# A change to a kernel

A Trainium2 kernel in raw Bass. Each change is traced through the code before it is run; then its result is given, and at the end why.

## The inputs

From the reference program:

~~~python
D_MODEL = 1024
BATCH = 1
SEQ = 512
DEPTH = 1
DIFF_HEADS = 4
DIFF_QK_DIM = 64
DIFF_V_DIM = 2 * DIFF_QK_DIM
DIFF_WIDTH = DIFF_HEADS * DIFF_V_DIM
MOBA_HEADS = 8
MOBA_HEAD_DIM = 64
MOBA_WIDTH = MOBA_HEADS * MOBA_HEAD_DIM
MOBA_BLOCK = 256
MOBA_TOPK = 3
MOBA_Q_CHUNK = 16
MIX_WIDTH = DIFF_WIDTH + MOBA_WIDTH
IN_WIDTH = 4 * DIFF_WIDTH + 4 * MOBA_WIDTH
N_BUCKETS = 32
MAX_DISTANCE = 128
N_BIAS_HEADS = DIFF_HEADS + MOBA_HEADS
Q_BLOCK = 128
NORM_EPS = 1e-6
SUBLN_EPS = 1e-5
NEG = -1e30
kernel_name = "hymba_diff_moba_hybrid"
_drawn_inputs = setup_inputs
def setup_inputs(seed: int = 0) -> dict:
    key = jax.random.key(seed)
    ks = jax.random.split(key, 8)
    x = jax.random.normal(ks[0], (BATCH, SEQ, D_MODEL), jnp.float32)
    norm_pre_g = 1.0 + 0.02 * jax.random.normal(ks[1], (DEPTH, D_MODEL), jnp.float32)
    w_in = jax.random.normal(ks[2], (DEPTH, D_MODEL, IN_WIDTH), jnp.float32) * D_MODEL ** -0.5
    diff_lambda = 0.1 * jax.random.normal(ks[3], (DEPTH, 4, DIFF_QK_DIM), jnp.float32)
    diff_subln_g = 1.0 + 0.02 * jax.random.normal(ks[4], (DEPTH, DIFF_V_DIM), jnp.float32)
    w_out = jax.random.normal(ks[5], (DEPTH, MIX_WIDTH, D_MODEL), jnp.float32) * MIX_WIDTH ** -0.5
    norm_post_g = 1.0 + 0.02 * jax.random.normal(ks[6], (DEPTH, D_MODEL), jnp.float32)
    rel_bias = 0.2 * jax.random.normal(ks[7], (N_BUCKETS, N_BIAS_HEADS), jnp.float32)
    return {"x": x, "norm_pre_g": norm_pre_g, "w_in": w_in, "diff_lambda": diff_lambda,
            "diff_subln_g": diff_subln_g, "w_out": w_out, "norm_post_g": norm_post_g,
            "rel_bias": rel_bias}
def setup_inputs(seed=0):
    import zlib
    import numpy as np
    out = dict(_drawn_inputs(seed))
    spreads = {}
    factors = {'diff_lambda': 8.0, 'diff_subln_g': 4.119, 'norm_post_g': 3.88}
    for name, (base, spread) in spreads.items():
        noise = np.random.default_rng([zlib.crc32(name.encode()), seed]).standard_normal(out[name].shape)
        drawn = base * np.exp(spread * noise) if base else spread * noise
        out[name] = __import__('jax').numpy.asarray(drawn.astype(out[name].dtype))
    for name, factor in factors.items():
        out[name] = (out[name] * factor).astype(out[name].dtype)
    return out
~~~

## The kernel

This version passes the check below.

~~~python
import math
from contextlib import ExitStack
import concourse.bass as bass
from concourse import mybir
def bass_hymba_diff_moba_layer(
    nc: bass.Bass,
    x: bass.AP,
    norm_pre_g: bass.AP,
    w_in: bass.AP,
    diff_lambda: bass.AP,
    diff_subln_g: bass.AP,
    w_out: bass.AP,
    norm_post_g: bass.AP,
    rel_bias: bass.AP,
    out: bass.AP,
):
    fp32 = mybir.dt.float32
    fp16 = mybir.dt.float16
    ALU = mybir.AluOpType
    ACT = mybir.ActivationFunctionType
    P = 128
    SEQ, DM = x.shape[1], x.shape[2]
    TILES = SEQ // P
    KT = DM // P
    WIDTH = SEQ
    DH = 64
    CHUNKS = WIDTH // P
    DIFF_HEADS = 4
    HEADS = rel_bias.shape[1]
    BUCKETS = rel_bias.shape[0]
    MAX_DISTANCE = 128
    NORM_EPS, SUBLN_EPS = 1e-6, 1e-5
    LAMBDA_INIT = 0.8 - 0.6 * math.exp(-0.3 * 0)
    MASKED = -3e38
    W_SCALE = 64.0
    Q_SCALE = DH ** -0.5 / W_SCALE
    U_SCALE = 1.0 / W_SCALE
    ROOT_MEAN = DM ** -0.5
    GATE_SCALE = 2.0 * W_SCALE
    D = WIDTH
    GROUPS = [("v", 0, 2 * D), ("q", 0, 0), ("k", 0, D), ("v", 1, 6 * D), ("k", 1, 5 * D), ("q", 1, 4 * D),
              ("g", 1, 7 * D), ("g", 0, 3 * D)]
    IN_UNITS = len(GROUPS) * TILES
    Y_UNITS = 2 * TILES
    UNITS = IN_UNITS + Y_UNITS
    QUARTERS = 4 * (len(GROUPS) + 2)
    DOWN = list(range(TILES - 1, -1, -1))
    def unit_of(u):
        if u >= IN_UNITS:
            y = u - IN_UNITS
            return "y", y % 2, DOWN[y // 2], len(GROUPS) + y % 2
        kind, region, _ = GROUPS[u // TILES]
        i = u % TILES
        return kind, region, DOWN[i] if kind == "g" else i, u // TILES
    UNIT = {unit_of(u)[:3]: u for u in range(UNITS)}
    STEPS = [(r, t, c) for r in range(2) for t in DOWN for c in range(CHUNKS)]
    NSTEP = len(STEPS)
    SLOTS = NSTEP + 2
    HALF = NSTEP // 2
    FIRST_UNITS = 3 * TILES
    shares = [(2, 1)] * HALF + [(2, 2)] * (HALF // 2) + [(1, 1)] * (HALF // 2) + [(2, 2), (0, 2)]
    quarters = iter((u, q) for u in range(FIRST_UNITS, UNITS) for q in range(4))
    FILL = [tuple([next(quarters) for _ in range(n)] for n in share) for share in shares]
    FILL_END = [[u for part in FILL[j] for u, q in part if q == 3] for j in range(SLOTS)]
    WARM_UP = (10, 8)
    FILL_LAST = list(quarters)
    LAST_UNITS = [u for u, q in FILL_LAST if q == 3]
    SPLIT_AHEAD = 4
    SPLIT_IN_SLOT = [[FIRST_UNITS + SPLIT_AHEAD + j] if FIRST_UNITS + SPLIT_AHEAD + j < QUARTERS else []
                     for j in range(SLOTS)]
    AT_HALF = {HALF + 4 * (i + 1) + 2 + half: (DOWN[i], half) for i in range(TILES - 1) for half in range(2)}
    AT_ORDER = [(t, half) for t in DOWN for half in range(2)]
    def at_bank(t, half):
        return ((2 * TILES - 1 - t) + (half if t == 0 else 0)) % 2
    POST_SLOT = {STEPS[i][:2]: i + 2 for i in range(NSTEP) if i % 4 == 3}
    PT_ORDER_X = [("x", 0, 0), ("x", 0, 1), ("x", 2, 0)]
    SCORE_USES_X = 2
    PT_ORDER = list(PT_ORDER_X)
    for j in range(SLOTS):
        if 1 <= j <= NSTEP:
            PT_ORDER.append(("p", j - 1))
    PT_USE = {k: n for n, k in enumerate(PT_ORDER)}
    X_USES = len(PT_ORDER_X)
    X_PARTS = [2] + [1] * (TILES - 1)
    def x_count(t, part=0):
        return sum(X_PARTS[:t]) + part + 1
    def pt_use(*key):
        return PT_USE[key] - X_USES
    x_v = x[0].rearrange("(t p) d -> t p d", p=P)
    out_v = out[0].rearrange("(t p) d -> t p d", p=P)
    w_in_v = w_in[0].rearrange("(k p) n -> p k n", p=P)
    w_out_v = w_out[0].rearrange("(k p) n -> p k n", p=P)
    ROW = SEQ + P
    bias_rows = nc.dram_tensor("bias_rows", (HEADS, ROW), fp32, kind="Internal")
    strip_view = bass.AP(tensor=bias_rows, offset=0, ap=[[1, P], [ROW, HEADS], [1, SEQ]])
    def first_distance(b):
        exact = BUCKETS // 2
        if b <= exact:
            return b
        return next(n for n in range(exact, SEQ + 1)
                    if n == SEQ or min(exact + int(math.log(n / exact) / math.log(MAX_DISTANCE / exact)
                                                   * (BUCKETS - exact)), BUCKETS - 1) >= b)
    ctx = ExitStack()
    with ctx:
        def sb(name, shape, dt=fp32):
            return ctx.enter_context(nc.sbuf_tensor(name, shape, dt))
        def sem(name):
            return ctx.enter_context(nc.semaphore(name))
        arena = sb("arena", [P, 4 * DM])
        x_sb = arena[:, :].rearrange("p (t d) -> p t d", t=TILES)
        neglog = arena[:, 0:2 * DM].rearrange("p (b m n) -> p b m n", b=2, m=2)
        probs = arena[:, 2 * DM:4 * DM].rearrange("p (b m n) -> p b m n", b=2, m=2)
        area = sb("area", [P, 4 * DM])
        ht = area[:, :].bitcast(fp16).rearrange("p (h k s) -> p h k s", h=2, k=KT)
        y_sb = area[:, 2 * DM:4 * DM].rearrange("p (b d) -> p b d", b=2)
        stage = sb("stage", [P, 4, 2 * WIDTH])
        w_hi = sb("w_hi", [P, 3, KT, WIDTH], fp16)
        w_lo = sb("w_lo", [P, 3, KT, WIDTH], fp16)
        q_hi = sb("q_hi", [P, 2 * CHUNKS, SEQ], fp16)
        q_lo = sb("q_lo", [P, 2 * CHUNKS, SEQ], fp16)
        at_hi = q_hi[:, 0:CHUNKS, :].rearrange("p c (e s) -> p (c e) s", s=P).rearrange("p (b e) s -> p b e s", b=2)
        at_lo = q_lo[:, 0:CHUNKS, :].rearrange("p c (e s) -> p (c e) s", s=P).rearrange("p (b e) s -> p b e s", b=2)
        k_hi = sb("k_hi", [P, 2 * CHUNKS, SEQ], fp16)
        k_lo = sb("k_lo", [P, 2 * CHUNKS, SEQ], fp16)
        v_hi = sb("v_hi", [P, TILES, 2 * WIDTH], fp16)
        v_lo = sb("v_lo", [P, TILES, 2 * WIDTH], fp16)
        gates = sb("gates", [P, 2, TILES, WIDTH])
        strips = sb("strips", [P, HEADS, SEQ])
        pt_hi = sb("pt_hi", [P, 2, 2, SEQ], fp16)
        pt_lo = sb("pt_lo", [P, 2, 2, SEQ], fp16)
        g_row = sb("g_row", [P, DM])
        subln = sb("subln", [P, 2 * DH])
        tanh_sb = sb("tanh_sb", [P, 2, WIDTH])
        heads_out = sb("heads_out", [P, WIDTH])
        junk = sb("junk", [P, DM], fp16)
        ident = sb("ident", [P, P])
        negmax = sb("negmax", [P, NSTEP, 2])
        sums = sb("sums", [P, NSTEP, 2])
        rsums = sb("rsums", [P, NSTEP, 2])
        ratio = sb("ratio", [P, HALF])
        lam_in = sb("lam_in", [P, 4, DH])
        lam_junk = sb("lam_junk", [P, 2, DH])
        lam_dot = sb("lam_dot", [P, 2])
        lam_exp = sb("lam_exp", [P, 2])
        neglam = sb("neglam", [P, 1])
        minus_half = sb("minus_half", [P, 4])
        x_sq = sb("x_sq", [P, TILES])
        x_ms = sb("x_ms", [P, TILES])
        x_rstd = sb("x_rstd", [P, TILES])
        sub_sq = sb("sub_sq", [P, TILES, DIFF_HEADS])
        sub_ms = sb("sub_ms", [P, TILES, DIFF_HEADS])
        sub_rstd = sb("sub_rstd", [P, TILES, DIFF_HEADS])
        y_sq = sb("y_sq", [P, TILES, 2])
        y_part = sb("y_part", [P, TILES])
        y_ms = sb("y_ms", [P, TILES])
        y_rstd = sb("y_rstd", [P, TILES])
        row_sb = tanh_sb[0:HEADS, :, :].rearrange("p b n -> p (b n)")[:, 0:ROW]
        rel_t = tanh_sb[0:HEADS, :, :].rearrange("p b n -> p (b n)")[:, ROW:ROW + BUCKETS]
        unit_ps = ctx.enter_context(nc.psum_tensor("unit_ps", [P, 2, 512], fp32))
        score_ps = ctx.enter_context(nc.psum_tensor("score_ps", [P, 2, 512], fp32))
        pt_ps = ctx.enter_context(nc.psum_tensor("pt_ps", [P, 2, 512], fp32))
        o_ps = ctx.enter_context(nc.psum_tensor("o_ps", [P, 2, 512], fp32))
        xt_banks = [pt_ps, score_ps]
        def x_part(t, part):
            n = KT // X_PARTS[t]
            banks = xt_banks[t % 2][:, part:part + 2 // X_PARTS[t], :]
            return (ht[:, :, part * n:(part + 1) * n, t * P:(t + 1) * P],
                    banks.rearrange("p b (k s) -> p (b k) s", s=P))
        x_loaded = [sem(f"x_loaded{t}") for t in range(TILES)]
        gpre_loaded = sem("gpre_loaded")
        gpost_loaded = sem("gpost_loaded")
        small_loaded = sem("small_loaded")
        rel_loaded = sem("rel_loaded")
        rows_stored = sem("rows_stored")
        strips_loaded = sem("strips_loaded")
        w_loaded = [sem(f"w_loaded{i}") for i in range(4)]
        xres_loaded = sem("xres_loaded")
        stored = [sem(f"stored{i}") for i in range(2)]
        stored_last = sem("stored_last")
        split_hi = sem("split_hi")
        split_lo = sem("split_lo")
        consts_ready = sem("consts_ready")
        ident_zero = sem("ident_zero")
        x_squared = sem("x_squared")
        x_mean = sem("x_mean")
        x_rstd_ready = sem("x_rstd_ready")
        xs_ready = sem("xs_ready")
        ht_hi_ready = sem("ht_hi_ready")
        ht_ready = sem("ht_ready")
        unit_done = sem("unit_done")
        unit_read = sem("unit_read")
        unit_freed = sem("unit_freed")
        row_built = sem("row_built")
        row_masked = sem("row_masked")
        lam_dots = sem("lam_dots")
        lam_exps = sem("lam_exps")
        lam_ready = sem("lam_ready")
        score_ready = sem("score_ready")
        logits_ready = sem("logits_ready")
        exp_done = sem("exp_done")
        rsum_ready = sem("rsum_ready")
        ratio_ready = sem("ratio_ready")
        combined = sem("combined")
        pt_ready = sem("pt_ready")
        pt_read = sem("pt_read")
        pt_freed = sem("pt_freed")
        values_done = sem("values_done")
        o_freed = sem("o_freed")
        sub_squared = sem("sub_squared")
        sub_mean = sem("sub_mean")
        sub_rstd_ready = sem("sub_rstd_ready")
        sub_scaled = sem("sub_scaled")
        gate_silu = sem("gate_silu")
        diff_gated = sem("diff_gated")
        gated = sem("gated")
        at_turned = sem("at_turned")
        at_read = sem("at_read")
        at_ready = sem("at_ready")
        y_weighted = sem("y_weighted")
        y_squared = sem("y_squared")
        y_part_ready = sem("y_part_ready")
        y_mean = sem("y_mean")
        y_rstd_ready = sem("y_rstd_ready")
        y_ready = sem("y_ready")
        diff_normed = sem("diff_normed")
        block = ctx.enter_context(nc.Block())
        @block.sync
        def _(sp):
            def load_quarter(n):
                if n >= 4:
                    sp.wait_ge(split_lo, n - 3)
                g, k = n // 4, 2 * (n % 4)
                if g < len(GROUPS):
                    col = GROUPS[g][2]
                    src = w_in_v[:, k:k + 2, col:col + WIDTH]
                else:
                    col = (g - len(GROUPS)) * WIDTH
                    src = w_out_v[:, k:k + 2, col:col + WIDTH]
                sp.dma_start(stage[:, n % 4, :].rearrange("p (k n) -> p k n", k=2), src)\
                    .then_inc(w_loaded[n % 4], 16)
            def load_x(t):
                sp.dma_start(x_sb[:, t, :], x_v[t]).then_inc(x_loaded[t], 16)
            load_x(0)
            sp.dma_start(g_row[:, :], norm_pre_g[0].partition_broadcast(P)).then_inc(gpre_loaded, 16)
            load_quarter(0)
            load_quarter(1)
            load_x(1)
            load_quarter(2)
            load_quarter(3)
            load_x(2)
            load_x(3)
            with nc.allow_non_contiguous_dma(reason="32 x 12 table, transposed once"):
                sp.dma_start(rel_t, rel_bias.rearrange("b h -> h b")).then_inc(rel_loaded, 16)
            sp.dma_start(lam_in[:, :, :], diff_lambda[0].partition_broadcast(P)).then_inc(small_loaded, 16)
            sp.dma_start(subln[:, :], diff_subln_g[0].partition_broadcast(P)).then_inc(small_loaded, 16)
            for n in range(4, 8):
                load_quarter(n)
            sp.wait_ge(row_built, 1)
            sp.dma_start(bias_rows.ap(), row_sb).then_inc(rows_stored, 16)
            load_quarter(8)
            sp.wait_ge(rows_stored, 16)
            sp.dma_start(strips[:, :, :], strip_view).then_inc(strips_loaded, 16)
            sp.wait_ge(xs_ready, x_count(TILES - 1))
            sp.dma_start(g_row[:, :], norm_post_g[0].partition_broadcast(P)).then_inc(gpost_loaded, 16)
            for n in range(9, QUARTERS):
                load_quarter(n)
            sp.wait_ge(split_lo, QUARTERS)
            sp.dma_start(stage[:, :, :], x[0].rearrange("(t p) d -> p t d", p=P)).then_inc(xres_loaded, 16)
            for i, t in enumerate(DOWN[:-1]):
                sp.wait_ge(y_ready, i + 1)
                sp.dma_start(out_v[t], y_sb[:, t % 2, :]).then_inc(stored[t % 2], 16)
            for half in range(2):
                cols = slice(half * WIDTH, (half + 1) * WIDTH)
                sp.wait_ge(y_ready, TILES + half)
                sp.dma_start(out_v[0][:, cols], y_sb[:, 0, cols]).then_inc(stored_last, 16)
            sp.wait_ge(stored[0], 16)
            sp.wait_ge(stored[1], 16 * 2)
            sp.wait_ge(stored_last, 16 * 2)
        @block.gpsimd
        def _(pool):
            nc.gpsimd.memset(ident[:, :], 0.0).then_inc(ident_zero, 1)
            nc.gpsimd.memset(minus_half[:, :], -0.5).then_inc(consts_ready, 1)
            pool.wait_ge(ident_zero, 1)
            nc.gpsimd.affine_select(out=ident[:, :], in_=ident[:, :], compare_op=ALU.not_equal, fill=1.0,
                                    base=0, pattern=[[-1, P]], channel_multiplier=1).then_inc(consts_ready, 1)
            pool.wait_ge(consts_ready, 2)
            for t in range(TILES):
                pool.wait_ge(x_squared, t + 1)
                nc.gpsimd.tensor_scalar(x_ms[:, t:t + 1], x_sq[:, t:t + 1], NORM_EPS, 1.0,
                                        ALU.add, ALU.mult).then_inc(x_mean, 1)
                pool.wait_ge(x_mean, t + 1)
                nc.gpsimd.tensor_tensor(x_rstd[:, t:t + 1], x_ms[:, t:t + 1], minus_half[:, 0:1],
                                        ALU.pow).then_inc(x_rstd_ready, 1)
            nc.gpsimd.memset(row_sb[:, 0:P - 1], MASKED).then_inc(row_masked, 1)
            pool.wait_ge(rel_loaded, 16)
            for b in range(BUCKETS):
                lo = first_distance(b)
                hi = first_distance(b + 1) if b + 1 < BUCKETS else SEQ + 1
                last = nc.gpsimd.tensor_copy(row_sb[:, P - 1 + lo:P - 1 + hi],
                                             rel_t[:, b:b + 1].to_broadcast([HEADS, hi - lo]))
                if b == BUCKETS - 1:
                    last.then_inc(row_built, 1)
            pool.wait_ge(small_loaded, 32)
            keep = (1.0 - LAMBDA_INIT) ** 2
            for i, t in enumerate(DOWN):
                pool.wait_ge(sub_squared, DIFF_HEADS * (i + 1))
                nc.gpsimd.tensor_scalar(sub_ms[:, t, :], sub_sq[:, t, :], 1.0 / (2 * DH * keep),
                                        SUBLN_EPS / keep, ALU.mult, ALU.add).then_inc(sub_mean, 1)
                pool.wait_ge(sub_mean, i + 1)
                nc.gpsimd.tensor_tensor(sub_rstd[:, t, :], sub_ms[:, t, :], minus_half[:, :],
                                        ALU.pow).then_inc(sub_rstd_ready, 1)
                pool.wait_ge(sub_rstd_ready, i + 1)
                rows = gates[:, 0, t, :].rearrange("p (h d) -> p h d", h=DIFF_HEADS)
                nc.gpsimd.tensor_tensor(rows, rows, sub_rstd[:, t, :].unsqueeze(2).to_broadcast([P, DIFF_HEADS, P]),
                                        ALU.mult).then_inc(sub_scaled, 1)
                pool.wait_ge(sub_scaled, i + 1)
                nc.gpsimd.tensor_tensor(rows, rows, subln[:, :].unsqueeze(1).to_broadcast([P, DIFF_HEADS, P]),
                                        ALU.mult).then_inc(diff_normed, 1)
            for i, t in enumerate(DOWN):
                pool.wait_ge(y_squared, 2 * i + 1)
                nc.gpsimd.tensor_scalar(y_part[:, t:t + 1], y_sq[:, t, 0:1], NORM_EPS * W_SCALE ** 2, 1.0,
                                        ALU.add, ALU.mult).then_inc(y_part_ready, 1)
                pool.wait_ge(y_part_ready, i + 1)
                pool.wait_ge(y_squared, 2 * (i + 1))
                nc.gpsimd.tensor_tensor(y_ms[:, t:t + 1], y_sq[:, t, 1:2], y_part[:, t:t + 1],
                                        ALU.add).then_inc(y_mean, 1)
                pool.wait_ge(y_mean, i + 1)
                nc.gpsimd.tensor_tensor(y_rstd[:, t:t + 1], y_ms[:, t:t + 1], minus_half[:, 0:1],
                                        ALU.pow).then_inc(y_rstd_ready, 1)
        @block.tensor
        def _(pe):
            def x_transposes(t, part=0):
                pe.wait_ge(xs_ready, x_count(t, part))
                if t >= 2:
                    pe.wait_ge(ht_ready, x_count(t - 2, X_PARTS[t - 2] - 1))
                n = KT // X_PARTS[t]
                for k in range(part * n, (part + 1) * n):
                    last = nc.tensor.transpose(xt_banks[t % 2][:, k // 4, (k % 4) * P:(k % 4 + 1) * P],
                                               x_sb[:, t, k * P:(k + 1) * P], ident[:, :])
                last.then_inc(pt_ready if t % 2 == 0 else score_ready, 1)
            def warm_up(n):
                for _ in range(n):
                    nc.tensor.matmul(unit_ps[:, 1, 0:P], ident[:, :], ident[:, :], start=True, stop=True)
            def unit_quarter(u, q):
                kind, half, i, g = unit_of(u)
                bank = unit_ps[:, u % 2, :]
                if q == 0:
                    if u >= IN_UNITS + 2:
                        pe.wait_ge(y_weighted, u - 1 - IN_UNITS)
                    elif u >= 2:
                        pe.wait_ge(unit_freed, u - 1)
                    if kind == "y":
                        pe.wait_ge(at_ready, 2 * (TILES - i))
                    else:
                        pe.wait_ge(ht_ready, x_count(i if kind in "vg" else TILES - 1))
                if (u, q) == (0, 2):
                    pe.wait_ge(ht_ready, 2)
                pe.wait_ge(split_lo, 4 * g + q + 1)
                for k in (2 * q, 2 * q + 1):
                    wh, wl = w_hi[:, g % 3, k, :], w_lo[:, g % 3, k, :]
                    if kind in "qk":
                        cols = slice(i * P, (i + 1) * P)
                        terms = [(wh[:, cols], ht[:, 0, k, :]), (wh[:, cols], ht[:, 1, k, :]),
                                 (wl[:, cols], ht[:, 0, k, :])]
                    elif kind == "y":
                        ah, al = at_hi[:, i % 2, k, :], at_lo[:, i % 2, k, :]
                        terms = [(ah, wh), (ah, wl), (al, wh)]
                    else:
                        rows = slice(i * P, (i + 1) * P)
                        hh, hl = ht[:, 0, k, rows], ht[:, 1, k, rows]
                        terms = [(hh, wh), (hh, wl), (hl, wh)]
                    for n, (a, b) in enumerate(terms):
                        last = nc.tensor.matmul(bank, a, b, start=(k == 0 and n == 0),
                                                stop=(k == KT - 1 and n == 2))
                if q == 3:
                    last.then_inc(unit_done, 1)
            def scores(i):
                r, t, c = STEPS[i]
                ch, n = r * CHUNKS + c, (t + 1) * P
                pe.wait_ge(unit_freed, max(UNIT["q", r, c], UNIT["k", r, c]) + 1)
                if i >= 1:
                    pe.wait_ge(logits_ready, 2 * i)
                rows = slice(t * P, (t + 1) * P)
                for n_term, (qs, ks) in enumerate(((q_hi, k_hi), (q_hi, k_lo), (q_lo, k_hi))):
                    for m in range(2):
                        part = slice(m * DH, (m + 1) * DH)
                        last = nc.tensor.matmul(score_ps[:, m, 0:n], qs[part, ch, rows], ks[part, ch, 0:n],
                                                start=(n_term == 0), stop=(n_term == 2))
                last.then_inc(score_ready, 1)
            def p_transposes(i):
                r, t, c = STEPS[i]
                if r == 0:
                    pe.wait_ge(combined, i + 1)
                else:
                    pe.wait_ge(exp_done, 2 * (i + 1))
                if pt_use("p", i):
                    pe.wait_ge(pt_freed, pt_use("p", i))
                for m in range(1 + r):
                    for k in range(t + 1):
                        cols = slice(k * P, (k + 1) * P)
                        last = nc.tensor.transpose(pt_ps[:, m, cols], probs[:, i % 2, m, cols], ident[:, :])
                last.then_inc(pt_ready, 1)
            def values(i):
                r, t, c = STEPS[i]
                o = i // 4
                if i % 4 == 0 and o >= 2:
                    pe.wait_ge(o_freed, o - 1)
                pe.wait_ge(unit_freed, UNIT["v", r, t] + 1)
                pe.wait_ge(pt_freed, pt_use("p", i) + 1)
                width = 2 * DH // (1 + r)
                for m in range(1 + r):
                    col = c * P + m * width
                    src = slice(r * WIDTH + col, r * WIDTH + col + width)
                    for k in range(t + 1):
                        ks = slice(k * P, (k + 1) * P)
                        ph, pl = pt_hi[:, i % 2, m, ks], pt_lo[:, i % 2, m, ks]
                        for n, (a, b) in enumerate(((ph, v_hi), (ph, v_lo), (pl, v_hi))):
                            last = nc.tensor.matmul(o_ps[:, o % 2, col:col + width], a, b[:, k, src],
                                                    start=(k == 0 and n == 0), stop=(k == t and n == 2))
                last.then_inc(values_done, 1)
            def a_transposes(t, half):
                pe.wait_ge(gated, TILES - t)
                pe.wait_ge(diff_gated, TILES - t)
                n = AT_ORDER.index((t, half))
                if half and t:
                    pe.wait_ge(at_ready, n)
                for e in range(CHUNKS):
                    cols = slice(e * P, (e + 1) * P)
                    last = nc.tensor.transpose(o_ps[:, at_bank(t, half), cols], gates[:, half, t, cols],
                                               ident[:, :])
                last.then_inc(at_turned, 1)
            pe.wait_ge(consts_ready, 2)
            warm_up(WARM_UP[0])
            for part in range(X_PARTS[0]):
                x_transposes(0, part)
            warm_up(WARM_UP[1])
            for u in range(FIRST_UNITS):
                for q in range(4):
                    unit_quarter(u, q)
                    if (u, q) == (0, 1):
                        x_transposes(1)
                if u + 2 < TILES:
                    x_transposes(u + 2)
            for j in range(SLOTS):
                if j < NSTEP:
                    scores(j)
                for u, q in FILL[j][0]:
                    unit_quarter(u, q)
                if j in AT_HALF:
                    a_transposes(*AT_HALF[j])
                if j >= 2:
                    values(j - 2)
                if 1 <= j <= NSTEP:
                    p_transposes(j - 1)
                for u, q in FILL[j][1]:
                    unit_quarter(u, q)
            for half in range(2):
                a_transposes(0, half)
            for u, q in FILL_LAST:
                unit_quarter(u, q)
        @block.scalar
        def _(act):
            last_square = []
            def square(dst, src, done, count, scale=ROOT_MEAN):
                if last_square:
                    act.wait_ge(*last_square.pop())
                n = src.shape[-1]
                nc.scalar.activation(junk[:, 0:n], src, ACT.Square, scale=scale, accum_out=dst).then_inc(done, 1)
                last_square.append((done, count))
            def split(n):
                g, k = n // 4, 2 * (n % 4)
                act.wait_ge(w_loaded[n % 4], 16 * (n // 4 + 1))
                if g >= 3:
                    act.wait_ge(unit_done, 4 * (g - 2))
                nc.scalar.activation(w_hi[:, g % 3, k:k + 2, :],
                                     stage[:, n % 4, :].rearrange("p (k n) -> p k n", k=2),
                                     ACT.Copy, scale=W_SCALE).then_inc(split_hi, 1)
            def unit(u):
                kind, r, i, g = unit_of(u)
                act.wait_ge(unit_done, u + 1)
                if kind == "y":
                    square(y_sq[:, i, r:r + 1], unit_ps[:, u % 2, :], y_squared, u - IN_UNITS + 1)
                    return
                src = unit_ps[:, u % 2, :]
                if kind == "g":
                    act.wait_ge(unit_freed, u - 1)
                    if r == 0 and TILES - 1 - i >= 2:
                        act.wait_ge(diff_gated, TILES - 2 - i)
                    ins = nc.scalar.activation(tanh_sb[:, u % 2, :], src, ACT.Tanh, scale=0.5 * U_SCALE)
                elif kind == "v":
                    ins = nc.scalar.activation(v_hi[:, i, r * WIDTH:(r + 1) * WIDTH], src, ACT.Copy,
                                               scale=U_SCALE)
                elif kind == "q":
                    ins = nc.scalar.activation(q_hi[:, r * CHUNKS + i, :], src, ACT.Copy, scale=Q_SCALE)
                else:
                    ins = nc.scalar.activation(k_hi[:, r * CHUNKS + i, :], src, ACT.Copy, scale=U_SCALE)
                ins.then_inc(unit_read, 1)
            def x_hi(t, part=0):
                if t % 2 == 0:
                    act.wait_ge(pt_ready, PT_USE["x", t, part] + 1)
                else:
                    act.wait_ge(score_ready, t // 2 + 1)
                dst, src = x_part(t, part)
                nc.scalar.activation(dst[:, 0], src, ACT.Copy).then_inc(ht_hi_ready, 1)
            def exps(i):
                r, t, c = STEPS[i]
                n = (t + 1) * P
                if i >= 2:
                    act.wait_ge(pt_ready, PT_USE["p", i - 2] + 1)
                for m in range(2):
                    act.wait_ge(logits_ready, 2 * i + m + 1)
                    nc.scalar.activation(probs[:, i % 2, m, 0:n], neglog[:, i % 2, m, 0:n], ACT.Exp,
                                         bias=negmax[:, i, m:m + 1], scale=-1.0,
                                         accum_out=sums[:, i, m:m + 1]).then_inc(exp_done, 1)
            def p_hi(i):
                r, t, c = STEPS[i]
                n = (t + 1) * P
                if i >= 2:
                    act.wait_ge(values_done, i - 1)
                act.wait_ge(pt_ready, PT_USE["p", i] + 1)
                nc.scalar.activation(pt_hi[:, i % 2, 0:1 + r, 0:n], pt_ps[:, 0:1 + r, 0:n],
                                     ACT.Copy).then_inc(pt_read, 1)
            def a_hi(t, half):
                n = AT_ORDER.index((t, half))
                act.wait_ge(at_turned, n + 1)
                if t < 2:
                    act.wait_ge(unit_done, UNIT["y", 1, t + 2] + 1)
                nc.scalar.activation(at_hi[:, t % 2, half * CHUNKS:(half + 1) * CHUNKS, :],
                                     o_ps[:, at_bank(t, half), :].rearrange("p (e s) -> p e s", s=P),
                                     ACT.Copy, scale=1.0 / GATE_SCALE).then_inc(at_read, 1)
            def x_square(t):
                act.wait_ge(x_loaded[t], 16)
                square(x_sq[:, t:t + 1], x_sb[:, t, :], x_squared, t + 1)
            x_square(0)
            split(0)
            x_hi(0, 0)
            x_hi(0, 1)
            split(1)
            x_square(1)
            split(2)
            split(3)
            x_square(2)
            x_hi(1)
            x_square(3)
            for u in range(FIRST_UNITS):
                if u + 2 < TILES:
                    x_hi(u + 2)
                split(u + SPLIT_AHEAD)
                unit(u)
                if u == 2:
                    act.wait_ge(lam_dots, 2)
                    nc.scalar.activation(lam_exp[:, :], lam_dot[:, :], ACT.Exp).then_inc(lam_exps, 1)
            for j in range(SLOTS):
                if j < NSTEP:
                    exps(j)
                if j in AT_HALF:
                    a_hi(*AT_HALF[j])
                if j >= 1 and j <= NSTEP:
                    p_hi(j - 1)
                for n in SPLIT_IN_SLOT[j]:
                    split(n)
                for u in FILL_END[j]:
                    unit(u)
                for (r, t), s in POST_SLOT.items():
                    if s == j and r == 0:
                        act.wait_ge(o_freed, TILES - t)
                        for h in range(DIFF_HEADS):
                            square(sub_sq[:, t, h:h + 1], gates[:, 0, t, h * P:(h + 1) * P], sub_squared,
                                   DIFF_HEADS * (TILES - 1 - t) + h + 1, scale=1.0)
            for half in range(2):
                a_hi(0, half)
            for u in LAST_UNITS:
                unit(u)
        @block.vector
        def _(dve):
            def split(n):
                g, k = n // 4, 2 * (n % 4)
                dve.wait_ge(split_hi, n + 1)
                nc.vector.scalar_tensor_tensor(w_lo[:, g % 3, k:k + 2, :],
                                               stage[:, n % 4, :].rearrange("p (k n) -> p k n", k=2), W_SCALE,
                                               w_hi[:, g % 3, k:k + 2, :], ALU.mult,
                                               ALU.subtract).then_inc(split_lo, 1)
            def unit(u):
                kind, r, i, g = unit_of(u)
                src = unit_ps[:, u % 2, :]
                if kind == "y":
                    dve.wait_ge(y_squared, u - IN_UNITS + 1)
                    if u == IN_UNITS:
                        dve.wait_ge(gpost_loaded, 16)
                    if i < 2:
                        dve.wait_ge(stored[i % 2], 16)
                    cols = slice(r * WIDTH, (r + 1) * WIDTH)
                    nc.vector.tensor_tensor(y_sb[:, i % 2, cols], src, g_row[:, cols], ALU.mult)\
                        .then_inc(y_weighted, 1)
                    return
                dve.wait_ge(unit_read, u + 1)
                if kind == "g" and r == 0:
                    nc.vector.scalar_tensor_tensor(tanh_sb[:, u % 2, :], tanh_sb[:, u % 2, :], 1.0, src,
                                                   ALU.add, ALU.mult).then_inc(unit_freed, 1)
                    dve.wait_ge(unit_freed, u + 1)
                    dve.wait_ge(diff_normed, TILES - i)
                    nc.vector.tensor_tensor(gates[:, 0, i, :], gates[:, 0, i, :], tanh_sb[:, u % 2, :],
                                            ALU.mult).then_inc(diff_gated, 1)
                    return
                if kind == "g":
                    ins = nc.vector.scalar_tensor_tensor(gates[:, r, i, :], tanh_sb[:, u % 2, :], 1.0, src,
                                                         ALU.add, ALU.mult)
                else:
                    if kind == "v":
                        hi, lo = (a[:, i, r * WIDTH:(r + 1) * WIDTH] for a in (v_hi, v_lo))
                    elif kind == "q":
                        hi, lo = (a[:, r * CHUNKS + i, :] for a in (q_hi, q_lo))
                    else:
                        hi, lo = (a[:, r * CHUNKS + i, :] for a in (k_hi, k_lo))
                    ins = nc.vector.scalar_tensor_tensor(lo, src, Q_SCALE if kind == "q" else U_SCALE, hi,
                                                         ALU.mult, ALU.subtract)
                ins.then_inc(unit_freed, 1)
            def x_norm(t, part=0):
                dve.wait_ge(x_rstd_ready, t + 1)
                if t == 0:
                    dve.wait_ge(gpre_loaded, 16)
                n = DM // X_PARTS[t]
                cols = slice(part * n, (part + 1) * n)
                nc.vector.scalar_tensor_tensor(x_sb[:, t, cols], x_sb[:, t, cols], x_rstd[:, t:t + 1],
                                               g_row[:, cols], ALU.mult, ALU.mult).then_inc(xs_ready, 1)
            def x_lo(t, part=0):
                dve.wait_ge(ht_hi_ready, x_count(t, part))
                dst, src = x_part(t, part)
                nc.vector.tensor_tensor(dst[:, 1], src, dst[:, 0], ALU.subtract).then_inc(ht_ready, 1)
            def logits(i):
                r, t, c = STEPS[i]
                n = (t + 1) * P
                if i >= 2:
                    dve.wait_ge(exp_done, 2 * (i - 1))
                dve.wait_ge(score_ready, SCORE_USES_X + i + 1)
                for m in range(2):
                    h = c if r == 0 else DIFF_HEADS + 2 * c + m
                    nc.vector.tensor_tensor_reduce(out=neglog[:, i % 2, m, 0:n], in0=score_ps[:, m, 0:n],
                                                   in1=strips[:, h, 0:n][:, ::-1], scale=-1.0, scalar=-MASKED,
                                                   op0=ALU.add, op1=ALU.min,
                                                   accum_out=negmax[:, i, m:m + 1]).then_inc(logits_ready, 1)
            def normalizers(i):
                r, t, c = STEPS[i]
                n = (t + 1) * P
                dve.wait_ge(exp_done, 2 * (i + 1))
                nc.vector.reciprocal(rsums[:, i, :], sums[:, i, :]).then_inc(rsum_ready, 1)
                if r == 0:
                    dve.wait_ge(rsum_ready, i + 1)
                    if i == 0:
                        dve.wait_ge(lam_ready, 1)
                    nc.vector.scalar_tensor_tensor(ratio[:, i:i + 1], rsums[:, i, 1:2], neglam[:, :],
                                                   sums[:, i, 0:1], ALU.mult, ALU.mult).then_inc(ratio_ready, 1)
                    dve.wait_ge(ratio_ready, i + 1)
                    p0, p1 = probs[:, i % 2, 0, 0:n], probs[:, i % 2, 1, 0:n]
                    nc.vector.scalar_tensor_tensor(p0, p1, ratio[:, i:i + 1], p0, ALU.mult,
                                                   ALU.add).then_inc(combined, 1)
            def p_lo(i):
                r, t, c = STEPS[i]
                n = (t + 1) * P
                dve.wait_ge(pt_read, pt_use("p", i) + 1)
                nc.vector.tensor_tensor(pt_lo[:, i % 2, 0:1 + r, 0:n], pt_ps[:, 0:1 + r, 0:n],
                                        pt_hi[:, i % 2, 0:1 + r, 0:n], ALU.subtract).then_inc(pt_freed, 1)
            def a_lo(t, half):
                dve.wait_ge(at_read, AT_ORDER.index((t, half)) + 1)
                chunks = slice(half * CHUNKS, (half + 1) * CHUNKS)
                nc.vector.scalar_tensor_tensor(
                    at_lo[:, t % 2, chunks, :].rearrange("p e s -> p (e s)"), o_ps[:, at_bank(t, half), :],
                    1.0 / GATE_SCALE, at_hi[:, t % 2, chunks, :].rearrange("p e s -> p (e s)"), ALU.mult,
                    ALU.subtract).then_inc(at_ready, 1)
            def head_rows(r, t, dst):
                i0 = r * HALF + 4 * (TILES - 1 - t)
                o = i0 // 4
                dve.wait_ge(values_done, i0 + 4)
                dve.wait_ge(rsum_ready, i0 + 4)
                heads = DIFF_HEADS * (1 + r)
                f = rsums[:, i0:i0 + 4, 0] if r == 0 else rsums[:, i0:i0 + 4, :].rearrange("p i m -> p (i m)")
                nc.vector.tensor_tensor(dst.rearrange("p (h d) -> p h d", h=heads),
                                        o_ps[:, o % 2, :].rearrange("p (h d) -> p h d", h=heads),
                                        f.unsqueeze(2).to_broadcast([P, heads, WIDTH // heads]),
                                        ALU.mult).then_inc(o_freed, 1)
            def gate_moba(t):
                i = TILES - 1 - t
                if i:
                    dve.wait_ge(gated, i)
                head_rows(1, t, heads_out[:, :])
                dve.wait_ge(o_freed, TILES + i + 1)
                nc.vector.tensor_tensor(gates[:, 1, t, :], heads_out[:, :], gates[:, 1, t, :],
                                        ALU.mult).then_inc(gated, 1)
            def finish_rows(t):
                i = TILES - 1 - t
                parts = 1 if t else 2
                dve.wait_ge(y_weighted, 2 * (i + 1))
                dve.wait_ge(y_rstd_ready, i + 1)
                if i == 0:
                    dve.wait_ge(xres_loaded, 16)
                for part in range(parts):
                    cols = slice(part * DM // parts, (part + 1) * DM // parts)
                    nc.vector.scalar_tensor_tensor(y_sb[:, t % 2, cols], y_sb[:, t % 2, cols],
                                                   y_rstd[:, t:t + 1], stage[:, t, cols], ALU.mult,
                                                   ALU.add).then_inc(y_ready, 1)
            x_norm(0, 0)
            x_norm(0, 1)
            split(0)
            x_lo(0, 0)
            x_lo(0, 1)
            split(1)
            x_norm(1)
            split(2)
            split(3)
            x_norm(2)
            x_lo(1)
            x_norm(3)
            dve.wait_ge(small_loaded, 32)
            for i in range(2):
                nc.vector.tensor_tensor_reduce(out=lam_junk[:, i, :], in0=lam_in[:, 2 * i, :],
                                               in1=lam_in[:, 2 * i + 1, :], scale=1.0, scalar=0.0,
                                               op0=ALU.mult, op1=ALU.add,
                                               accum_out=lam_dot[:, i:i + 1]).then_inc(lam_dots, 1)
            for u in range(FIRST_UNITS):
                if u + 2 < TILES:
                    x_lo(u + 2)
                split(u + SPLIT_AHEAD)
                unit(u)
                if u == 2:
                    dve.wait_ge(lam_exps, 1)
                    nc.vector.scalar_tensor_tensor(neglam[:, :], lam_exp[:, 1:2], -LAMBDA_INIT,
                                                   lam_exp[:, 0:1], ALU.add, ALU.subtract)\
                        .then_inc(lam_ready, 1)
            dve.wait_ge(strips_loaded, 16)
            for j in range(SLOTS):
                if j < NSTEP:
                    logits(j)
                if j in AT_HALF:
                    a_lo(*AT_HALF[j])
                if j >= 1 and j <= NSTEP:
                    p_lo(j - 1)
                if j < NSTEP:
                    normalizers(j)
                for (r, t), s in POST_SLOT.items():
                    if s == j and r == 1:
                        gate_moba(t)
                for t in DOWN[:-1]:
                    if UNIT["y", 1, t] in (FILL_END[j - 1] if j else []):
                        finish_rows(t)
                for n in SPLIT_IN_SLOT[j]:
                    split(n)
                for u in FILL_END[j]:
                    unit(u)
                for (r, t), s in POST_SLOT.items():
                    if s == j and r == 0:
                        head_rows(0, t, gates[:, 0, t, :])
            for half in range(2):
                a_lo(0, half)
            for u in LAST_UNITS:
                unit(u)
                if UNIT["y", 1, 1] == u - 1:
                    finish_rows(1)
            finish_rows(0)
_INS = ["x", "norm_pre_g", "w_in", "diff_lambda", "diff_subln_g", "w_out", "norm_post_g", "rel_bias"]
def kernel(**inputs):
    import numpy as _np
    import concourse.bacc as _bacc
    from concourse import mybir as _mybir
    from concourse.bass_utils import run_bass_kernel_spmd as _run
    nc = _bacc.Bacc("TRN2", target_bir_lowering=False, num_devices=1)
    arrays, args = {}, []
    for name in _INS:
        a = _np.ascontiguousarray(inputs[name])
        arrays[f"in_{name}_dram"] = a
        args.append(nc.dram_tensor(f"in_{name}_dram", a.shape, _mybir.dt.from_np(a.dtype),
                                   kind="ExternalInput").ap())
    shape = arrays["in_x_dram"].shape
    args.append(nc.dram_tensor("out_dram", shape, _mybir.dt.float32, kind="ExternalOutput").ap())
    bass_hymba_diff_moba_layer(nc, *args)
    r = _run(nc, [arrays], core_ids=[0])
    return r.results[0]["out_dram"]
~~~

## The check

Each version is built for the chip and then run in the instruction-level simulator with its race detector on. The run must end, and the outputs must be finite and agree with the reference within bounds. A version can fail by a data race, a semaphore race, a deadlock, NaN or inf, wrong values, a read of memory that it has not written, or a refusal by the build. The simulator fills memory that was never written with NaN and refuses most reads of bytes that still belong to an earlier tile.

## Change 1, to the kernel above

~~~diff
--- before.py
+++ after.py
@@ -63,6 +63,7 @@
     FILL = [tuple([next(quarters) for _ in range(n)] for n in share) for share in shares]
     FILL_END = [[u for part in FILL[j] for u, q in part if q == 3] for j in range(SLOTS)]
     WARM_UP = (10, 8)
+    XRES_SLOT = NSTEP - 7
     FILL_LAST = list(quarters)
     LAST_UNITS = [u for u, q in FILL_LAST if q == 3]
     SPLIT_AHEAD = 4
@@ -72,6 +73,11 @@
     AT_ORDER = [(t, half) for t in DOWN for half in range(2)]
     def at_bank(t, half):
         return ((2 * TILES - 1 - t) + (half if t == 0 else 0)) % 2
+    TWICE = [(-1, 0, 0, CHUNKS)] + [(4 * m - 3, m, 0, CHUNKS) for m in range(1, 4)]\
+        + [(14, 4, 0, 3), (16, 4, 3, 4)] + [(4 * m - 3, m, 0, CHUNKS) for m in range(5, 8)]
+    def twice_count(i):
+        return next(n + 1 for n, (_, m, c0, c1) in enumerate(TWICE) if m == i // 4 and c0 <= i % 4 < c1)
+    K_UNITS = [u for u in range(IN_UNITS) if unit_of(u)[0] == "k"]
     POST_SLOT = {STEPS[i][:2]: i + 2 for i in range(NSTEP) if i % 4 == 3}
     PT_ORDER_X = [("x", 0, 0), ("x", 0, 1), ("x", 2, 0)]
     SCORE_USES_X = 2
@@ -120,8 +126,7 @@
         q_lo = sb("q_lo", [P, 2 * CHUNKS, SEQ], fp16)
         at_hi = q_hi[:, 0:CHUNKS, :].rearrange("p c (e s) -> p (c e) s", s=P).rearrange("p (b e) s -> p b e s", b=2)
         at_lo = q_lo[:, 0:CHUNKS, :].rearrange("p c (e s) -> p (c e) s", s=P).rearrange("p (b e) s -> p b e s", b=2)
-        k_hi = sb("k_hi", [P, 2 * CHUNKS, SEQ], fp16)
-        k_lo = sb("k_lo", [P, 2 * CHUNKS, SEQ], fp16)
+        k_pair = sb("k_pair", [P, 2, 2 * CHUNKS, SEQ], fp16)
         v_hi = sb("v_hi", [P, TILES, 2 * WIDTH], fp16)
         v_lo = sb("v_lo", [P, TILES, 2 * WIDTH], fp16)
         gates = sb("gates", [P, 2, TILES, WIDTH])
@@ -130,8 +135,10 @@
         pt_lo = sb("pt_lo", [P, 2, 2, SEQ], fp16)
         g_row = sb("g_row", [P, DM])
         subln = sb("subln", [P, 2 * DH])
-        tanh_sb = sb("tanh_sb", [P, 2, WIDTH])
+        tanh_sb = strips[:, 0:2, :]
+        q_twice = sb("q_twice", [P, 2, 2, CHUNKS, P], fp16)
         heads_out = sb("heads_out", [P, WIDTH])
+        k_natural = heads_out[:, :].bitcast(fp16).rearrange("p (h s) -> p h s", h=2)
         junk = sb("junk", [P, DM], fp16)
         ident = sb("ident", [P, P])
         negmax = sb("negmax", [P, NSTEP, 2])
@@ -154,8 +161,9 @@
         y_part = sb("y_part", [P, TILES])
         y_ms = sb("y_ms", [P, TILES])
         y_rstd = sb("y_rstd", [P, TILES])
-        row_sb = tanh_sb[0:HEADS, :, :].rearrange("p b n -> p (b n)")[:, 0:ROW]
-        rel_t = tanh_sb[0:HEADS, :, :].rearrange("p b n -> p (b n)")[:, ROW:ROW + BUCKETS]
+        bias_area = q_twice[0:HEADS, :, :, :, :].rearrange("p b m c s -> p (b m c s)").bitcast(fp32)
+        row_sb = bias_area[:, 0:ROW]
+        rel_t = bias_area[:, ROW:ROW + BUCKETS]
         unit_ps = ctx.enter_context(nc.psum_tensor("unit_ps", [P, 2, 512], fp32))
         score_ps = ctx.enter_context(nc.psum_tensor("score_ps", [P, 2, 512], fp32))
         pt_ps = ctx.enter_context(nc.psum_tensor("pt_ps", [P, 2, 512], fp32))
@@ -190,6 +198,8 @@
         unit_done = sem("unit_done")
         unit_read = sem("unit_read")
         unit_freed = sem("unit_freed")
+        q_doubled = sem("q_doubled")
+        k_paired = sem("k_paired")
         row_built = sem("row_built")
         row_masked = sem("row_masked")
         lam_dots = sem("lam_dots")
@@ -238,6 +248,24 @@
                     src = w_out_v[:, k:k + 2, col:col + WIDTH]
                 sp.dma_start(stage[:, n % 4, :].rearrange("p (k n) -> p k n", k=2), src)\
                     .then_inc(w_loaded[n % 4], 16)
+            def double_queries(m, c0, c1):
+                r, t, _ = STEPS[4 * m]
+                if m:
+                    sp.wait_ge(score_ready, SCORE_USES_X + (4 * m - 3 if c0 == 0 else 4 * m + 1))
+                sp.wait_ge(unit_freed, UNIT["q", r, c1 - 1] + 1)
+                for head in range(2):
+                    src = q_hi[head * DH:(head + 1) * DH, r * CHUNKS + c0:r * CHUNKS + c1, t * P:(t + 1) * P]
+                    for half in range(2):
+                        sp.dma_start(q_twice[half * DH:(half + 1) * DH, m % 2, head, c0:c1, :], src)\
+                            .then_inc(q_doubled, 16)
+            def pair_keys(u):
+                _, r, c, _ = unit_of(u)
+                sp.wait_ge(unit_freed, u + 1)
+                for head in range(2):
+                    for part in range(2):
+                        half = (head + part) % 2
+                        sp.dma_start(k_pair[half * DH:(half + 1) * DH, head, r * CHUNKS + c, :],
+                                     k_natural[head * DH:(head + 1) * DH, part, :]).then_inc(k_paired, 16)
             def load_x(t):
                 sp.dma_start(x_sb[:, t, :], x_v[t]).then_inc(x_loaded[t], 16)
             load_x(0)
@@ -262,10 +290,25 @@
             sp.dma_start(strips[:, :, :], strip_view).then_inc(strips_loaded, 16)
             sp.wait_ge(xs_ready, x_count(TILES - 1))
             sp.dma_start(g_row[:, :], norm_post_g[0].partition_broadcast(P)).then_inc(gpost_loaded, 16)
-            for n in range(9, QUARTERS):
-                load_quarter(n)
-            sp.wait_ge(split_lo, QUARTERS)
-            sp.dma_start(stage[:, :, :], x[0].rearrange("(t p) d -> p t d", p=P)).then_inc(xres_loaded, 16)
+            for u in range(1, FIRST_UNITS):
+                load_quarter(u + 8)
+                if u == UNIT["q", 0, CHUNKS - 1]:
+                    double_queries(*TWICE[0][1:])
+                if u in K_UNITS:
+                    pair_keys(u)
+            for j in range(SLOTS):
+                for slot, m, c0, c1 in TWICE:
+                    if slot == j:
+                        double_queries(m, c0, c1)
+                if FIRST_UNITS + 8 + j < QUARTERS:
+                    load_quarter(FIRST_UNITS + 8 + j)
+                for u in FILL_END[j]:
+                    if u in K_UNITS:
+                        pair_keys(u)
+                if j == XRES_SLOT:
+                    sp.wait_ge(split_lo, QUARTERS)
+                    sp.dma_start(stage[:, :, :], x[0].rearrange("(t p) d -> p t d", p=P))\
+                        .then_inc(xres_loaded, 16)
             for i, t in enumerate(DOWN[:-1]):
                 sp.wait_ge(y_ready, i + 1)
                 sp.dma_start(out_v[t], y_sb[:, t % 2, :]).then_inc(stored[t % 2], 16)
@@ -377,15 +420,19 @@
             def scores(i):
                 r, t, c = STEPS[i]
                 ch, n = r * CHUNKS + c, (t + 1) * P
-                pe.wait_ge(unit_freed, max(UNIT["q", r, c], UNIT["k", r, c]) + 1)
+                pe.wait_ge(q_doubled, 64 * twice_count(i))
+                pe.wait_ge(unit_freed, UNIT["q", r, c] + 1)
+                pe.wait_ge(k_paired, 64 * (K_UNITS.index(UNIT["k", r, c]) + 1))
                 if i >= 1:
                     pe.wait_ge(logits_ready, 2 * i)
                 rows = slice(t * P, (t + 1) * P)
-                for n_term, (qs, ks) in enumerate(((q_hi, k_hi), (q_hi, k_lo), (q_lo, k_hi))):
-                    for m in range(2):
-                        part = slice(m * DH, (m + 1) * DH)
-                        last = nc.tensor.matmul(score_ps[:, m, 0:n], qs[part, ch, rows], ks[part, ch, 0:n],
-                                                start=(n_term == 0), stop=(n_term == 2))
+                for m in range(2):
+                    nc.tensor.matmul(score_ps[:, m, 0:n], q_twice[:, (i // 4) % 2, m, c, :],
+                                     k_pair[:, m, ch, 0:n], start=True, stop=False)
+                for m in range(2):
+                    part = slice(m * DH, (m + 1) * DH)
+                    last = nc.tensor.matmul(score_ps[:, m, 0:n], q_lo[part, ch, rows],
+                                            k_pair[part, m, ch, 0:n], start=False, stop=True)
                 last.then_inc(score_ready, 1)
             def p_transposes(i):
                 r, t, c = STEPS[i]
@@ -484,6 +531,7 @@
                 src = unit_ps[:, u % 2, :]
                 if kind == "g":
                     act.wait_ge(unit_freed, u - 1)
+                    act.wait_ge(logits_ready, NSTEP)
                     if r == 0 and TILES - 1 - i >= 2:
                         act.wait_ge(diff_gated, TILES - 2 - i)
                     ins = nc.scalar.activation(tanh_sb[:, u % 2, :], src, ACT.Tanh, scale=0.5 * U_SCALE)
@@ -493,7 +541,9 @@
                 elif kind == "q":
                     ins = nc.scalar.activation(q_hi[:, r * CHUNKS + i, :], src, ACT.Copy, scale=Q_SCALE)
                 else:
-                    ins = nc.scalar.activation(k_hi[:, r * CHUNKS + i, :], src, ACT.Copy, scale=U_SCALE)
+                    if u != K_UNITS[0]:
+                        act.wait_ge(k_paired, 64 * K_UNITS.index(u))
+                    ins = nc.scalar.activation(k_natural[:, 0, :], src, ACT.Copy, scale=U_SCALE)
                 ins.then_inc(unit_read, 1)
             def x_hi(t, part=0):
                 if t % 2 == 0:
@@ -611,7 +661,7 @@
                     elif kind == "q":
                         hi, lo = (a[:, r * CHUNKS + i, :] for a in (q_hi, q_lo))
                     else:
-                        hi, lo = (a[:, r * CHUNKS + i, :] for a in (k_hi, k_lo))
+                        hi, lo = k_natural[:, 0, :], k_natural[:, 1, :]
                     ins = nc.vector.scalar_tensor_tensor(lo, src, Q_SCALE if kind == "q" else U_SCALE, hi,
                                                          ALU.mult, ALU.subtract)
                 ins.then_inc(unit_freed, 1)
@@ -682,6 +732,8 @@
                 i = TILES - 1 - t
                 if i:
                     dve.wait_ge(gated, i)
+                else:
+                    dve.wait_ge(k_paired, 64 * len(K_UNITS))
                 head_rows(1, t, heads_out[:, :])
                 dve.wait_ge(o_freed, TILES + i + 1)
                 nc.vector.tensor_tensor(gates[:, 1, t, :], heads_out[:, :], gates[:, 1, t, :],
~~~

### Trace

1. The hunks in order.
 - `XRES_SLOT = NSTEP - 7` = 25 (NSTEP = 2·4·4 = 32, SLOTS = 34).
 - `TWICE`, `twice_count`: schedule of query copies; `K_UNITS`: the units of kind k.
 - `k_hi`/`k_lo` become `k_pair` [P,2,8,512] fp16.
 - `tanh_sb` becomes an alias of `strips[:, 0:2, :]`; `q_twice` [P,2,2,4,128] fp16 is new; `k_natural` aliases `heads_out`.
 - `row_sb`/`rel_t` move into `q_twice`.
 - Semaphores `q_doubled`, `k_paired`.
 - SP: `double_queries`, `pair_keys`, a reordered load loop.
 - PE: `scores` uses four matmuls. ACT: g waits for `logits_ready` 32, k writes `k_natural`. DVE: k unit, `gate_moba` wait.

2. Units. GROUPS: v0 units 0-3, q0 4-7, k0 8-11, v1 12-15, k1 16-19, q1 20-23, g1 24-27, g0 28-31, y 32-39. QUARTERS = 40. K_UNITS = [8,9,10,11,16,17,18,19]. FIRST_UNITS = 12. The quarters from unit 12 number 28·4 = 112. FILL: slots 0-15 get 3 each (48: units 12-23), slots 16-23 get 4 each (32: units 24-31), slots 24-31 get 2 each (16: units 32-35), slots 32 and 33 get 4 and 2, leaving 10 for FILL_LAST.

3. FILL_END. Slot j (0-15) finishes after 3(j+1) quarters: unit 12 at quarter 4, slot 1; 13 at 8, slot 2; 14 at 12, slot 3; 15 at 16, slot 5; 16 at 20, slot 6; 17 at 24, slot 7; 18 at 28, slot 9; 19 at 32, slot 10; 20 at 36, slot 11; 21 at 40, slot 13; 22 at 44, slot 14; 23 at 48, slot 15. Units 24-31 finish at slots 16-23.

4. Does the new g wait deadlock? `act.wait_ge(logits_ready, NSTEP)` asks for 32. `logits` increments twice per step ("accum_out=negmax[...]).then_inc(logits_ready, 1)" for m in 2), so 32 means 16 steps, 0-15. Unit 24 is reached by ACT in slot 16, after `exps(16)`, which itself waits for 33 and 34. So it is satisfied already. The aliased area is `strips[:, 0:2]`, heads 0 and 1, read only by r = 0 steps (c = 0,1). Steps 0-15 are r = 0; r = 1 uses heads 4-11. The alias closes.

5. Are other tanh writers or readers touched? Only units of kind g. Strips are loaded by DMA before DVE waits `strips_loaded`, and logits 0-15 follow it, so tanh follows the DMA.

6. `row_sb` bytes. q_twice per partition: 2·2·4·128 = 2048 fp16 = 4096 bytes = 1024 fp32. ROW + BUCKETS = 640 + 32 = 672, within. The slice `q_twice[0:HEADS...]` rearranged is contiguous. Readers of `row_sb`: the bias_rows DMA. First writer over it: `double_queries(0,0,4)`, issued on SP after `sp.wait_ge(rows_stored, 16)`. That closes it; Pool's reads of `rel_t` precede `row_built`. The memset of `row_sb[:, 0:P-1]` and the copies write disjoint columns, and row_built on the last Pool copy only, as before: Pool instructions start at HEADS = 12 partitions, one core.

7. SP order, loads. After `load_quarter(8)`, u = 1..11 loads 9..19; then slot j loads 20 + j, up to j = 19 (39). All of 9..39 appear once. `load_quarter(n)` waits `split_lo >= n-3`.
 Splits: first loop splits u+4, so u = 0..11 gives 4..15; slot j gives 16+j. Load u+8 waits split_lo u+5, meaning splits 0..u+4, which ACT/DVE issue at trip u, before unit(u). For u = 11: load 19 waits 16. Slot j: load 20+j waits split_lo 17+j, i.e. split 16+j, made in slot j before `unit`. Split 16+j needs stage n = 16+j loaded: issued at slot j-4 or in the first loop. Good.

8. SP in the first loop. u = 7: `double_queries(0,0,4)`: m = 0, no score wait, `unit_freed >= UNIT["q",0,3]+1` = 8. DVE's unit(7) increments it; DVE trip 7 comes after split(11), which needs load 11 (u = 3). SP at u = 7 has issued load 15 already. Fine. u = 8: load 16 waits split_lo 13, then `pair_keys(8)` waits unit_freed 9. Trip 8 needs split(12), loaded. Fine. Trip 9: split 13 then unit 9 on ACT: waits `k_paired 64*1`, from pair_keys(8): 4 DMAs of 16. Good, no dependency on later SP work: pair_keys(8) is issued after load 16 and unit_freed 9. Load 17 (u = 9) waits split_lo 14: split(13) precedes unit(9). Good. Up to u = 11: pair_keys(11) waits unit_freed 12.

9. SP in slots. Slot j order: TWICE, then load 20+j, then pair_keys. `double_queries(1,..)` at slot 1 waits `score_ready >= 2 + 4*1-3` = 3: that is scores(0), as x tiles 1 and 3 give 2. q_twice half 1 was previously not used by m = 0, but was `bias_area`'s upper half? Row 672 fp32 reaches byte 2688 > 2048, ordered by rows_stored. Good. m = 2 at slot 5: waits 2+5 = 7, scores 0-4 done. Half 0 was read by scores 0-3: safe. General m: 4m-3 counts scores 0..4m-4; the previous user m-2 has steps up to 4m-5. Safe.
 m = 4 (r = 1, t = 3): slot 14, c 0..2, score_ready ≥ 15, `unit_freed >= UNIT["q",1,2]+1` = 23. Unit 22 is ended in slot 14. But SP is stuck at slot 14's TWICE before load 34; does unit 22 in slot 14 need load 34? PE fill in slot 14 uses unit 22/23, group 5, splits ≤ 23: no. Split in slot 14 is 30, load 30 issued slot 10. Good. m = 4's second entry, slot 16, c = 3: score_ready ≥ 2+17 = 19, meaning scores 0..16 done, and unit 23 freed (slot 15). Slot 16's score(16) needs `twice_count(16)`.

10. `twice_count`. Entries: index 0 m0, 1-3 m1-3, 4 m4 (c0-2), 5 m4 (c3), 6-8 m5-7. Counts: i = 16-18 → 5; i = 19 → 6; i = 20 → 7. Is 64 per entry right? Two heads × two halves = 4 DMAs ×16 = 64. Semaphore total 9·64 = 576. scores(16) needs 320.
 Why does entry 5 wait score 16? Entry 3's half 1 (m = 3) is not its target; m%2 = 0 holds m = 2's steps 8-11. Fine.

11. Are semaphore counts unsafe across in-flight entries? Suspicion: entry n+1's DMAs' increments could fill the count for entry n, since the DMA page warns that two DMAs sharing one semaphore can let a wait pass early through partial increments. scores(4) (m = 1) waits 128. Entry 2 (m = 2) issues only after score_ready ≥ 7, i.e. scores(4), which already waited 128 complete. Entry m+1 waits score 4m+1-1 = 4m, the first step of m. So every entry is issued after the prior one was fully waited. Entry 5 waits scores(16), the first user of entry 4. Entry 6 (m = 5, slot 17): score_ready ≥ 2+17 = 19, scores 0..16 done; that does not cover entry 5, whose first user is scores(19). So entries 5 and 6 are both in flight on `q_doubled`: wait 64·6 = 384 at scores(19) can be met by entry 6's increments while entry 5 is not landed.

12. Does anything between hold SP? Slot 16 issues entry 5 (count 320→384), slot 16: load 36 waits split_lo 33, i.e. split 32 in slot 16, group 8, which needs `unit_done 4*(8-2)` = 24, unit 23. Slot 17's `double_queries(5,0,4)` waits score_ready 19 and unit_freed 24, both already met. No wait on `q_doubled` by SP. Load 36's split_lo wait gives time but orders nothing with the entry 5 DMAs. So at scores(19), `pe.wait_ge(q_doubled, 384)` can be met by a mix. Are the increments from the same queue? The DMA page says completion is not FIFO per issuing engine. The wait of scores(19) at 384 is reachable by different increments: a semaphore race.

13. Same check for `k_paired`. ACT's k unit waits `64*index`, before writing `k_natural`, so pair n+1 issues only after pair n complete. Closed. Within an entry four DMAs share one, and the full sum is waited: fine.

14. Is the 5/6 pair exact, correcting for 4 → 5? Entry 5 needs scores 0..16 done; scores(16) waited 320. Yes. Entry 6 requires `4*5-3 = 17`, plus 2 = 19, the same value as entry 5's `4*4+1+2 = 19`. Identical thresholds, so no scores step consuming entry 5 lies between. The gap is certain in order, not just timing.

15. Data consequence and remaining places. `q_twice` half 1 for m = 5: steps 12-15 were read; scores 0..16 are done. No overlap with entry 5's memory. The math: K=128 matmul gives q_hi·(k_hi+k_lo): head 0 half 0 = k_hi, half 1 = k_lo; head 1 half 1 = k_hi, half 0 = k_lo. Then q_lo uses `k_pair[part, m]`, k_hi in both cases. Right. Moving K terms at start partition 64 match.

16. at_hi reuses q_hi chunks 0-3 (r = 0); first `a_hi` at slot 22 or so, after r = 0 copies finished, which scores(12-15) waited for. `heads_out` first write waits k_paired 512. XRES at slot 25 waits split_lo 40: split 39 in slot 23, unit_done 28 needed: unit 27 in slot 19. SP goes on. SBUF: tanh's 4096 bytes leave, q_twice's 4096 enter; total unchanged.

17. Weighing. Deadlock, aliasing and values close on the printed lines. One fault stays: entries 5 and 6 of `TWICE` in flight together on `q_doubled` while `pe.wait_ge(q_doubled, 64 * 6)` at scores(19) can be satisfied by either. With the race detector on, the forecast is a semaphore race; the reads of q_twice c = 3 unordered with their DMA would be the second face of the same fault.

Verdict before the run: it fails with a semaphore race (chance of passing: 14 in 100).

### Result

The version failed with a semaphore race.

~~~text
SemaphoreRace: PE (I-1664) waits for semaphore $131 q_doubled >= 384, which can be met by SP (I-205) (incremented it to 336), SP (I-206) (incremented it to 352), SP (I-207) (incremented it to 368), SP (I-208) (incremented it to 384) and also by SP (I-213) (incremented it to 400), SP (I-214) (incremented it to 416), SP (I-215) (incremented it to 432), SP (I-216) (incremented it to 448): on hardware the wait may pass after either.
~~~

## Trying a fix

Step 11 found this: PE's `q_doubled` wait for 384 should count SP I-205 to I-208, entry 5, but entry 6's I-213 to I-216, reaching 448, may fill it. Entry 6 must follow entry 5's completion; an SP wait supplies that without delaying it to scores(19).

~~~diff
--- before.py
+++ after.py
@@ -298,6 +298,7 @@
                     pair_keys(u)
             for j in range(SLOTS):
-                for slot, m, c0, c1 in TWICE:
+                for n, (slot, m, c0, c1) in enumerate(TWICE):
                     if slot == j:
+                        sp.wait_ge(q_doubled, 64 * n)
                         double_queries(m, c0, c1)
                 if FIRST_UNITS + 8 + j < QUARTERS:
~~~

Before entry n, SP now waits for exactly the 64·n increments of the entries it has already issued, so entry 6 comes after all those that make 384. The wait depends only on issued DMAs and cannot deadlock; the other entries were already ordered through `scores`. `k_paired` is chained by ACT's waits. What remains is a fault hidden behind this one, such as an unordered reuse of `q_twice` or `stage`, though the counts show none. Chance of passing: 88 in 100.

The patched version passed the check.

The run confirms that with `sp.wait_ge(q_doubled, 64 * n)` no race is left that the check reports; the patched version was not run on a chip. The patch cures the fault. It gives up the overlap of entries 5 and 6, and SP issues load 37 after that wait too. The waits before the other entries repeat an order that `scores` already gave, and no run tested any of them alone. The printed lines show no other place to mend.

## Why change 1 failed

The rule is in the message and in the Trainium skill's "DMA: Bandwidth & Descriptors": DMAs in flight that share a semaphore can let a wait pass early, and completion is not FIFO per issuing engine. An increment outside the count is safe once it is ordered after the wait or after the counted increments.

Before the change, `scores` read `q_hi` directly behind `unit_freed`, which DVE alone raises, in order. A chip could read an old query in `q_twice`; not run.

The trace in hindsight. The forecast before the first run was right. Step 11 decided it, and step 14 confirmed it with the equal thresholds of 19; both hold.

The sentence in step 11 that every entry is issued after the prior one was fully waited is too wide, and the same step corrects it for entry 6. Step 6 says that the Pool instructions start at 12 partitions; those on `row_sb` start at partition 0 and cover 12, which is still one core. The message bears out step 12, that the wait of load 36 on `split_lo` does not order the two entries. No second fault was named; the unordered read in step 17 belongs to the same one, and the patched version removes it.

To carry over. When batches of DMAs share one counting semaphore and a wait counts only the earlier batches, check that every later increment is ordered after that wait or after all the increments that it counts; a wait on another semaphore serves only if it implies one of the two.
